# A change to a kernel

A Trainium2 kernel in Tile. Each change is traced through the code before it is run; then its result is given, and at the end why.

## The inputs

From the reference program:

~~~python
D_MODEL = 2048
BATCH = 1
SEQ = 512
DEPTH = 1
HEAD_DIM = 64
Q_BLOCK = 128
RMS_EPS = 1e-6
MASK_VALUE = -1e30
ALIBI_MAX_EXP = 8.0
FOX_HEADS = 7
NSA_HEADS = 8
NSA_KV_GROUPS = 2
NSA_CMP_LEN = 32
NSA_CMP_STRIDE = 16
NSA_SEL_BLOCK = 64
NSA_TOP_N = 16
NSA_WINDOW = 512
NSA_FORCE_SCORE = 1e4
DIL_CONFIGS = ((128, 1), (512, 4), (2048, 16))
DIL_HEADS_PER_GROUP = 3
DIL_HEADS = DIL_HEADS_PER_GROUP * len(DIL_CONFIGS)
DIFF_HEADS = 4
DIFF_QK_DIM = 64
DIFF_V_DIM = 2 * DIFF_QK_DIM
MIX_WIDTH = (FOX_HEADS + NSA_HEADS + DIL_HEADS) * HEAD_DIM + DIFF_HEADS * DIFF_V_DIM
D_FF = ((8 * D_MODEL + 3 * 256 - 1) // (3 * 256)) * 256
NSA_KV = NSA_KV_GROUPS * HEAD_DIM
N_IN = sum(w for _, w in IN_SPLITS)
kernel_name = 'hybrid_parallel_head_decoder'
_drawn_inputs = setup_inputs
def setup_inputs(seed: int = 0) -> dict:
    key = jax.random.key(seed)
    ks = jax.random.split(key, 18)
    D = D_MODEL
    def nrm(k, shape, scale):
        return jax.random.normal(k, shape, jnp.float32) * scale
    return {
        'x': nrm(ks[0], (BATCH, SEQ, D), 1.0),
        'c': nrm(ks[1], (BATCH, D), 1.0),
        'ada_w': nrm(ks[2], (DEPTH, D, 6 * D), 0.5 * D ** -0.5),
        'ada_b': nrm(ks[3], (DEPTH, 6 * D), 0.02),
        'norm_mix_g': 1.0 + nrm(ks[4], (DEPTH, D), 0.02),
        'norm_ffn_g': 1.0 + nrm(ks[5], (DEPTH, D), 0.02),
        'w_in': nrm(ks[6], (DEPTH, D, N_IN), D ** -0.5),
        'fox_f_bias': 3.0 + nrm(ks[7], (DEPTH, FOX_HEADS), 0.5),
        'nsa_cmp_w1': nrm(ks[8], (DEPTH, 2, NSA_CMP_LEN * HEAD_DIM, HEAD_DIM), (NSA_CMP_LEN * HEAD_DIM) ** -0.5),
        'nsa_cmp_w2': nrm(ks[9], (DEPTH, 2, HEAD_DIM, HEAD_DIM), 1.5 * HEAD_DIM ** -0.5),
        'nsa_cmp_pos': nrm(ks[10], (DEPTH, 2, NSA_CMP_LEN, HEAD_DIM), 0.1),
        'diff_lambda': nrm(ks[11], (DEPTH, 4, DIFF_QK_DIM), 0.1),
        'diff_subln_g': 1.0 + nrm(ks[12], (DEPTH, DIFF_V_DIM), 0.02),
        'w_out': nrm(ks[13], (DEPTH, MIX_WIDTH, D), MIX_WIDTH ** -0.5),
        'ffn_w_gate': nrm(ks[14], (DEPTH, D, D_FF), D ** -0.5),
        'ffn_w_up': nrm(ks[15], (DEPTH, D, D_FF), D ** -0.5),
        'ffn_w_down': nrm(ks[16], (DEPTH, D_FF, D), D_FF ** -0.5),
        'final_norm_g': 1.0 + nrm(ks[17], (D,), 0.02),
    }
def setup_inputs(seed=0):
    import zlib
    import numpy as np
    out = dict(_drawn_inputs(seed))
    spreads = {}
    factors = {'norm_mix_g': 8.0,
     'norm_ffn_g': 8.0,
     'fox_f_bias': 3.723,
     'nsa_cmp_pos': 8.0,
     'diff_lambda': 4.813,
     'diff_subln_g': 42.997,
     'final_norm_g': 8.208}
    for name, (base, spread) in spreads.items():
        noise = np.random.default_rng([zlib.crc32(name.encode()), seed]).standard_normal(out[name].shape)
        drawn = base * np.exp(spread * noise) if base else spread * noise
        out[name] = __import__('jax').numpy.asarray(drawn.astype(out[name].dtype))
    for name, factor in factors.items():
        out[name] = (out[name] * factor).astype(out[name].dtype)
    return out
~~~

## The kernel

This version passes the check below. Parts that the changes do not touch are left out, as marked.

~~~python
import math
from collections import deque
from contextlib import ExitStack
import numpy as np
import concourse.bass as bass
import concourse.tile as tile
from concourse import mybir
from concourse._compat import with_exitstack
from concourse.masks import make_identity
F32 = mybir.dt.float32
F32R = mybir.dt.float32r
AF = mybir.ActivationFunctionType
OP = mybir.AluOpType
AX = mybir.AxisListType
S, D, DFF, NIN = 512, 2048, 5632, 5919
KT = D // 128
TB = S // 128
HD = 64
EPS = 1e-6
DBG = None
NEG = -1e30
FOX_Q, FOX_K, FOX_V, FOX_F = 0, 448, 896, 1344
NSA_Q, CMP_K, GATE = 1351, 1863, 2631
DIL_Q, DIL_K, DIL_V = 2655, 3231, 3807
DIFF_Q, DIFF_K, DIFF_V = 4383, 4895, 5407
NSA_SLOPE = [float(np.float32(2.0 ** (-8.0 * h / 8))) for h in range(1, 9)]
DIL_SLOPE = [float(np.float32(2.0 ** (-8.0 * h / 9))) for h in range(1, 10)]
DIFF_SLOPE = [float(np.float32(2.0 ** (-8.0 * h / 4))) for h in range(1, 5)]
LAM_INIT = 0.8 - 0.6 * math.exp(-0.0)
class Stream:
    def __init__(self, nc, pool, raw_bufs, split_bufs):
        self.nc, self.pool = nc, pool
        self.items, self.loaded, self.his, self.los, self.pos = [], 0, 0, 0, 0
        self.rb, self.sb = raw_bufs, split_bufs
    def add(self, nk, ncol, parts, views=None, patch=None, use=None, keep=False):
        self.items.append(dict(nk=nk, ncol=ncol, parts=parts, views=views, patch=patch, use=use, keep=keep))
    def load(self, n):
        nc = self.nc
        while self.loaded < min(n, len(self.items)):
            it = self.items[self.loaded]
            raw = self.pool.tile([128, 512], F32, name="wraw", tag="wraw", bufs=self.rb)
            for r0, src in it.get("rows", ()):
                nc.sync.dma_start(raw[r0:r0 + 64], src)
            dst = raw[:, 0:it["nk"] * it["ncol"]].rearrange("p (k c) -> p k c", k=it["nk"])
            for c0, w, src in it["parts"]:
                nc.sync.dma_start(dst[:, :, c0:c0 + w], src)
            it["raw"] = raw
            self.loaded += 1
    def split_hi(self, n):
        nc = self.nc
        while self.his < min(n, len(self.items)):
# ... lines 52 to 55 left out
            else:
                it["hi"] = self.pool.tile([128, 512], F32R, name="whi", tag="whi", bufs=self.sb)
# ... lines 58 to 63 left out
    def split_lo(self, n):
        nc = self.nc
        self.split_hi(n)
        while self.los < min(n, len(self.items)):
            it = self.items[self.los]
            raw = it.pop("raw")
            if not it["use"]:
                it["lo"] = self.pool.tile([128, 512], F32R, name="wlo", tag="wlo", bufs=self.sb)
                w = it["nk"] * it["ncol"]
                for of, to in it["views"] or [(lambda t: t[:, 0:w],) * 2]:
                    nc.vector.tensor_tensor(to(it["lo"]), of(raw), to(it["hi"]).bitcast(F32), OP.subtract)
# ... lines 75 to 77 left out
            self.load(self.los + self.rb - it["keep"])
    def get(self):
        while True:
            it = self.items[self.pos]
            self.split_lo(self.pos + 1)
            self.pos += 1
            if not it["use"]:
                return it.pop("hi"), it.pop("lo"), it["nk"], it["ncol"]
    def ahead(self):
        n, p, q = 0, self.pos, self.pos
        while p < len(self.items) and n < self.sb - 2:
            if not self.items[p]["use"]:
                n, q = n + 1, p
            p += 1
        self.split_lo(q)
        self.split_hi(p)
class Pump:
    def __init__(self, width, held, base):
        self.width, self.held, self.base = width, held, base
        self.waiting, self.active, self.chain = deque(), [], deque(maxlen=6)
        self.now, self.credit, self.n, self.ended = 0.0, 0.0, 0, {0}
    def add(self, prep, steps, after=0, chained=False, wait=0.0):
        self.n += 1
        self.waiting.append(dict(prep=prep, steps=steps, n=self.n, after=after, chained=chained, wait=wait, done=0,
                                 due=0.0))
        return self.n
    def prepare(self, n):
        for u in list(self.waiting)[0:n]:
            if u["prep"]:
                u["prep"]()
                u["prep"], u["due"] = None, self.now + u["wait"]
    def may(self, u, due):
        if due and u["due"] > self.now:
            return False
        if u["chained"]:
            c = list(self.chain)
            if u in c:
                c = c[0:c.index(u)]
            if c and c[-1]["done"] <= u["done"]:
                return False
            for start, end, n in self.held:
                if u["done"] == start and sum(1 for v in c if start < v["done"] <= end) >= n:
                    return False
        return True
    def step(self, due=False):
        self.prepare(3)
        for u in self.active:
            if self.may(u, due):
                break
        else:
            for u in self.waiting:
                if u["chained"] or u["after"] in self.ended:
                    break
            else:
                u = None
            if not u or len(self.active) >= self.width or u["after"] not in self.ended or not self.may(u, due):
                return bool(self.active) and not due and self.force()
            self.waiting.remove(u)
            self.active.append(u)
            if u["chained"]:
                self.chain.append(u)
        self.go(u)
        return True
    def force(self):
        raise RuntimeError("attention's steps wait for each other")
    def go(self, u):
        try:
            cost, wait = next(u["steps"])
        except StopIteration as e:
            cost, wait = e.value
            self.active.remove(u)
            self.ended.add(u["n"])
        u["done"] += 1
        if u["n"] in self.ended:
            u["done"] = 99
        self.now += cost
        u["due"] = self.now + wait
        self.credit -= cost + self.base
    def run(self, us, ratio):
        self.now += us
        self.credit = min(self.credit + us * ratio, 1.5)
        while self.credit > 0 and self.step(True):
            pass
    def until(self, n):
        while n not in self.ended and self.step():
            pass
    def drain(self):
        while self.step():
            pass
BASE = 0.5
FOX_DIL = [("f0", "f1"), ("f2", "f3"), ("f4", "f5"), ("f6", "d2"), ("d0", "d1"), ("d3", "d4"), ("d6", "d7"), ("d5", "d8")]
def _cols(which, head):
    base = {"qf": FOX_Q, "kf": FOX_K, "vf": FOX_V, "qd": DIL_Q, "kd": DIL_K, "vd": DIL_V}[which + head[0]]
    return (HD, base + HD * int(head[1]))
PROJ = [([("k", 0), ("k", 1), ("k", 2)], [(384, FOX_K)]), ([("v", 0), ("v", 1), ("v", 2)], [(384, FOX_V)])]
PROJ += [([("q", p), ("k", p), ("v", p)], [_cols(w, h) for w in "qkv" for h in FOX_DIL[p]]) for p in range(3, 8)]
PROJ += [([("q", 8 + h), ("k", 8 + h), ("v", 8 + h)],
          [(128, DIFF_Q + 128 * h), (128, DIFF_K + 128 * h), (128, DIFF_V + 128 * h)]) for h in range(4)]
OUT_GROUPS = [(0, 3), (3, 3), (6, 3), (9, 3), (12, 4)]
FFN_CHUNKS = [range(4 * i, min(4 * i + 4, DFF // 256)) for i in range(6)]
FFN_ORDER = []
for _i, _ch in enumerate(FFN_CHUNKS):
    FFN_ORDER += [("gu", p) for p in _ch if _i == 0 or p != _ch[0]]
    if _i + 1 < len(FFN_CHUNKS):
        FFN_ORDER.append(("gu", FFN_CHUNKS[_i + 1][0]))
    FFN_ORDER.append(("down", [f for p in _ch for f in (2 * p, 2 * p + 1)], _i + 1 == len(FFN_CHUNKS)))
@with_exitstack
def block_kernel(ctx: ExitStack, tc: tile.TileContext, a, out):
# ... lines 186 to 189 left out
    const = ctx.enter_context(tc.tile_pool(name="const", bufs=1))
    dram = ctx.enter_context(tc.tile_pool(name="dram", bufs=1, space=bass.MemoryType.DRAM))
    psum = ctx.enter_context(tc.tile_pool(name="psum", bufs=1, space=bass.MemoryType.PSUM))
    main = ctx.enter_context(tc.tile_pool(name="main", bufs=1))
    ms = Stream(nc, main, 8, 6)
    before_ffn = ctx.enter_context(ExitStack())
    qk_pool = before_ffn.enter_context(tc.tile_pool(name="qk", bufs=1))
    def bank(tag, bufs=1):
        return psum.tile([128, 512], F32, name="ps_" + tag, tag=tag, bufs=bufs)
    def acc_bank():
        return bank("acc", 3)
    def mm(o, l, r, start, stop):
        nc.tensor.matmul(o, l, r, start=start, stop=stop)
    def mm3(o, lh, ll, rh, rl, first, last):
        mm(o, lh, rh, first, False)
        mm(o, lh, rl, False, False)
        mm(o, ll, rh, False, last)
    def rows(src, r0, nk, c0, ncol, ld):
        return bass.AP(tensor=src.tensor, offset=src.offset + r0 * ld + c0,
                       ap=[[ld, 128], [128 * ld, nk], [1, ncol]])
    early = ctx.enter_context(ExitStack())
    start_pool = early.enter_context(tc.tile_pool(name="start", bufs=1))
    def uv_tile(pool):
        return pool.tile([128, S], F32, name="uv", tag="uv", bufs=2)
# ... lines 214 to 217 left out
    QK_BUFS = 14
    def qk_tile():
        return qk_pool.tile([128, S], F32, name="qk", tag="qk", bufs=QK_BUFS)
    xn = []
    def x_load():
        t, g = divmod(len(xn), 4)
        xt = qk_tile()
        nc.sync.dma_start(xt, x[0, t * 128:(t + 1) * 128, 512 * g:512 * g + 512])
        xn.append(xt)
    for _ in range(QK_BUFS):
# ... lines 228 to 231 left out
    wf = const.tile([128, KT, 7], F32, name="wf")
    nc.scalar.dma_start(wf, rows(w_in, 0, KT, FOX_F, 7, NIN))
    fb = const.tile([128, 7], F32, name="fb")
    nc.scalar.dma_start(fb, a["fox_f_bias"][0:1, :].to_broadcast([128, 7]))
    nc.scalar.dma_start(lv, a["diff_lambda"])
    gsub = const.tile([128, 1], F32, name="gsub")
    nc.scalar.dma_start(gsub, a["diff_subln_g"].rearrange("l p -> p l"))
    ident = const.tile([128, 128], F32, name="ident")
    make_identity(nc, ident)
    ones = const.tile([128, 128], F32, name="ones")
    nc.vector.memset(ones, 1.0)
    esel = const.tile([128, 2], F32, name="esel")
# ... lines 244 to 246 left out
    def iota(t, pattern, base, cm):
        nc.gpsimd.iota(t, pattern=pattern, base=base, channel_multiplier=cm,
                       allow_small_or_imprecise_dtypes=True)
    def keep(t, pattern, base, cm, fill):
        nc.gpsimd.affine_select(t, t, pattern=pattern, compare_op=OP.is_ge, fill=fill, base=base,
                                channel_multiplier=cm)
    tri = const.tile([128, 128], F32, name="tri")
    nc.gpsimd.memset(tri, 0.0)
    keep(tri, [[-1, 128]], 0, 1, NEG)
    triu = const.tile([128, 128], F32, name="triu")
    nc.gpsimd.memset(triu, 1.0)
    keep(triu, [[1, 128]], 0, -1, 0.0)
    Tc = const.tile([128, TB, 32], F32, name="Tc")
    iota(Tc, [[-1024, TB], [128, 32]], 248, -8)
    keep(Tc, [[128, TB], [-16, 32]], -31, 1, NEG)
    rv = const.tile([128, TB], F32, name="rv")
# ... lines 263 to 268 left out
    pb = bank("pt", 2)
    nc.tensor.transpose(pb[:, 0:16], ce, ident[0:16, 0:16])
    ccol = const.tile([128, 16], F32, name="ccol")
    nc.vector.tensor_copy(ccol, pb[:, 0:16])
    pb = bank("pt", 2)
    nc.tensor.transpose(pb[:, 0:128], vecs, ident)
    vcol = const.tile([128, 128], F32, name="vcol")
    nc.vector.tensor_copy(vcol, pb[:, 0:128])
    b1p = const.tile([128, 2, 16], F32, name="b1p")
    nc.vector.tensor_scalar(b1p[:, 0], vcol[:, 16:32], 1.0, None, op0=OP.add)
    nc.vector.tensor_scalar(b1p[:, 1], vcol[:, 64:80], 1.0, None, op0=OP.add)
    A1 = const.tile([128, 16], F32, name="A1")
    H1 = const.tile([128, 16], F32, name="H1")
    G1 = const.tile([128, 16], F32, name="G1")
    A2 = const.tile([128, 16], F32, name="A2")
    H2 = const.tile([128, 16], F32, name="H2")
    def lam_col():
        nc.vector.tensor_tensor(lm, lv[:, 0:4:2], lv[:, 1:4:2], OP.mult)
        ls = const.tile([1, 2], F32, name="ls")
        nc.vector.tensor_reduce(ls, lm, axis=AX.X, op=OP.add)
        nc.scalar.activation(ls, ls, AF.Exp)
        nl = const.tile([1, 2], F32, name="nl")
# ... lines 291 to 293 left out
        pb = bank("pt", 2)
        mm(pb[:, 0:2], ones[0:1, :], nl, True, True)
        nlam = const.tile([128, 1], F32, name="nlam")
# ... lines 297 to 300 left out
    ADA_BUFS = 6
    ada_r = []
    def ada_load():
        n = len(ada_r)
        if n < 64:
            kp, sec, jq = n // 8, 1 - n % 2, (n % 8) // 2
            t = start_pool.tile([128, 4, 256], F32, name="adar", tag="adar", bufs=ADA_BUFS)
            nc.sync.dma_start(t, rows(ada_w, 512 * jq, 4, sec * D + 256 * kp, 256, 6 * D))
            ada_r.append(t)
    xT = start_pool.tile([128, KT, S], F32, name="xT")
    xTd = [dram.tile([128, S], F32, name=f"xTd{k}") for k in range(KT)]
    ssq = const.tile([128, TB, 4], F32, name="ssq")
    rs1 = const.tile([128, TB], F32, name="rs1")
# ... lines 314 to 332 left out
    def rstd_of(ss, n):
        nc.vector.tensor_scalar(ss, ss, 1.0 / n, EPS, op0=OP.mult, op1=OP.add)
        nc.scalar.activation(ss, ss, AF.Sqrt)
        nc.vector.reciprocal(ss, ss)
    rstd_of(rs1, D)
    rb = start_pool.tile([128, S], F32, name="rb")
    pb = bank("pt", 2)
# ... lines 340 to 346 left out
    def u_tiles(k):
        uh[k] = main.tile([128, S], F32R, name="uh", tag="uh", bufs=KT)
        ul[k] = main.tile([128, S], F32R, name="ul", tag="ul", bufs=KT)
    def u_hi(pool, k, src, rb, A, H):
        u_tiles(k)
        v = uv_tile(pool)
        nc.vector.scalar_tensor_tensor(v, src, A[:, k:k + 1], rb, op0=OP.mult, op1=OP.mult)
        nc.scalar.activation(uh[k], v, AF.Identity, bias=H[:, k:k + 1])
        return lambda: nc.vector.scalar_tensor_tensor(ul[k], v, H[:, k:k + 1], uh[k].bitcast(F32), op0=OP.add,
                                                      op1=OP.subtract)
    def ada_do(kp):
        pb = bank("pv")
        ac = start_pool.tile([128, 256], F32, name="ac", tag="ac", bufs=1)
# ... lines 360 to 373 left out
        R = start_pool.tile([128, 256], F32, name="R", tag="R", bufs=1)
        nc.scalar.copy(R, pb[:, 0:256])
        pb = bank("pv")
# ... lines 377 to 386 left out
    mixd = [dram.tile([128, S], F32, name=f"mixd{i}") for i in range(16)]
    cumd = dram.tile([8, S], F32, name="cumd")
    wdd = dram.tile([9, S], F32, name="wdd")
    G2 = {}
    mh, ml = [None] * 16, [None] * 16
    def ada_chunks():
        late = []
        def piece(sec, q, j, box):
            def use(raw):
                if j == 0:
                    box["acc"] = const.tile([128, 512], F32, name="aacc", tag="aacc", bufs=2)
                    nc.vector.tensor_scalar(box["acc"], raw, ccol[:, 0:1], None, op0=OP.mult)
                else:
                    nc.vector.scalar_tensor_tensor(box["acc"], raw, ccol[:, j:j + 1], box["acc"], op0=OP.mult, op1=OP.add)
                if j == 3 and late:
                    late.pop()()
                if j == 15:
                    late.append(lambda: finish(sec, q, box["acc"]))
            return use
# ... lines 406 to 430 left out
    spare = [lambda: bank("pt", 2)]
    ada_more = ada_chunks()
    def add_ada(n):
        for _ in range(n):
            f = next(ada_more, None)
            if f:
                f()
    def mix_use(k):
        def use(raw):
            mh[k] = main.tile([128, S], F32R, name="uh", tag="uh", bufs=KT)
            ml[k] = main.tile([128, S], F32R, name="ul", tag="ul", bufs=KT)
            if 7 <= k < 12:
                r = slice(64 if k == 7 else 0, 128)
                nc.vector.tensor_tensor(raw[r], raw[r], mix_w.pop()[r], OP.mult)
            nc.scalar.copy(mh[k], raw)
            nc.vector.tensor_tensor(ml[k], raw, mh[k].bitcast(F32), OP.subtract)
        return use
    mix_w = []
    def mix_items(k):
        if 7 <= k < 12:
            r = (2 * k - 15, 2 * k - 14)
            ms.add(1, 512, [], use=mix_w.append, keep=True)
            ms.items[-1]["rows"] = [(64 * i, wdd[h:h + 1, :].to_broadcast([64, S])) for i, h in enumerate(r) if h >= 0]
        ms.add(1, 512, [(0, 512, mixd[k][:, None, :])], use=mix_use(k))
    def main_items():
        n = 0
        for names, cols in PROJ:
            for k in range(KT):
                c0, ps = 0, []
                for w, c in cols:
                    ps.append((c0, w, rows(w_in, 128 * k, 1, c, w, NIN)))
                    c0 += w
                ms.add(1, 384, ps)
                add_ada(k % 8 < 6)
                while names is PROJ[-1][0] and n < k - 5:
                    mix_items(n)
                    n += 1
        for d0, nd in OUT_GROUPS:
            for k in range(KT):
                ms.add(1, 128 * nd, [(0, 128 * nd, rows(a["w_out"], 128 * k, 1, 128 * d0, 128 * nd, D))])
                while d0 == 0 and n < min(12, k + 11):
                    mix_items(n)
                    n += 1
                add_ada(1)
        for chunk in FFN_ORDER:
            if chunk[0] == "gu":
                for k in range(KT):
                    ms.add(1, 512, [(0, 256, rows(a["ffn_w_gate"], 128 * k, 1, 256 * chunk[1], 256, DFF)),
                                    (256, 256, rows(a["ffn_w_up"], 128 * k, 1, 256 * chunk[1], 256, DFF))])
                    add_ada(chunk[1] > 0)
            else:
                for dc in range(4):
                    for f in chunk[1]:
                        ms.add(1, 512, [(0, 512, rows(a["ffn_w_down"], 128 * f, 1, 512 * dc, 512, D))])
    def f_patch(k):
        def patch(hi, lo):
            if lo is None:
                nc.scalar.copy(hi[:, 280:287], wf[:, k, :])
                return
            nc.vector.tensor_tensor(lo[:, 280:287], wf[:, k, :], hi[:, 280:287].bitcast(F32), OP.subtract)
        return patch
    def start_banks():
        return [acc_bank() for _ in range(3)] + [bank("sc", 2), bank("sc", 2), bank("pt", 2), bank("pt", 2)]
# ... lines 494 to 505 left out
    part = {1: [], 2: []}
# ... lines 507 to 514 left out
    def ada_step():
        while plan and plan[0][0] <= slot[0]:
            next(plan.popleft()[1])
        slot[0] += 1
# ... lines 519 to 547 left out
    att = att_stack.enter_context(tc.tile_pool(name="att", bufs=1))
    cmp_k, cmp_v, slc_k, slc_vT, win_k, win_vT, gfT = part[1]
    nsa_q, fox_q = part[2][0:4], part[2][4:7]
    T8 = att.tile([128, 512], F32, name="T8")
    iota(T8, [[8, 512]], -8 * 384, -8)
    keep(T8, [[-1, 512]], 384, 1, NEG)
    T0 = att.tile([128, 256], F32, name="T0")
# ... lines 555 to 557 left out
    T1 = att.tile([128, 128], F32, name="T1")
    iota(T1, [[32, 128]], 0, -32)
    keep(T1, [[-1, 128]], 0, 1, NEG)
    T2 = att.tile([128, 128], F32, name="T2")
# ... lines 562 to 565 left out
    def att_tile(tag, bufs, shape=(128, 512)):
        return att.tile(list(shape), F32, name="at_" + tag, tag=tag, bufs=bufs)
    def v_tile():
        return att_tile("v", 5)
    def b_tile():
        return att_tile("b", 4)
    def stage_tile():
        return att_tile("stage", 2)
    pump = Pump(6, [(0, 2, 2), (2, 3, 2)], BASE)
    def unit(subs, pv, cols, start=True, stop=True, weight=None, extra=None, fin=None, save=()):
# ... lines 576 to 598 left out
        for i, h, b in save:
            nc.gpsimd.tensor_copy(dmx[:, h, b:b + 1], st[:, i:i + 1])
            nc.gpsimd.tensor_copy(dzz[:, h, b:b + 1], st[:, 4 + i:5 + i])
        yield 0, 2.4 + 1.7e-3 * n
        pts = []
        for i, sb in enumerate(subs):
            m = sb["n"]
            pb = bank("pt", 2)
            for j in range(m // 128):
                nc.tensor.transpose(pb[:, 128 * j:128 * j + 128], ps[i][:, 128 * j:128 * j + 128], ident)
            pt = att_tile("pT", 4)
            (nc.vector.tensor_copy if i and m > 128 else nc.scalar.copy)(pt[:, 0:m], pb[:, 0:m])
            pts.append(pt)
        yield 0.9e-3 * n, 1.3
        if "o" not in pv:
            pv["o"] = bank("pv")
        o = pv["o"]
        for j in range(max(sb["n"] for sb in subs) // 128):
            for i, sb in enumerate(subs):
                h, nb = sb["half"], sb["n"] // 128
                if j < nb:
                    mm(o[64 * h:64 * h + 64, cols], sb["v"](j), pts[i][:, 128 * j:128 * j + 128],
                       start and j == 0, stop and j == nb - 1)
        if extra:
            extra(o)
# ... lines 624 to 638 left out
        for h, m, _ in heads:
            nc.scalar.dma_start(mixd[m // 2][64 * (m % 2):64 * (m % 2) + 64, :], sg[64 * h:64 * h + 64, :])
    def prep_once(f):
        done = []
        def g():
            if not done:
                done.append(1)
                f()
        return g
    G = att_tile("G", 1, (128, TB, 24))
    cq8 = att_tile("cq8", 1, (128, TB, 7))
    def gates():
        pb = bank("pt", 2)
# ... lines 652 to 679 left out
        pb = bank("pt", 2)
# ... lines 681 to 685 left out
        pb = bank("pt", 2)
# ... lines 687 to 692 left out
    def turn(src, dst):
        pb = bank("pt", 2)
        for j in range(TB):
            nc.tensor.transpose(pb[:, 128 * j:128 * j + 128], src[:, 128 * j:128 * j + 128], ident)
        nc.vector.tensor_copy(dst, pb)
        yield from ()
        return 0.44, 0
# ... lines 700 to 716 left out
    def compress():
        pb = bank("pt", 2)
        nc.tensor.transpose(pb[:, 0:32], cp, ident[0:32, 0:32])
        pos = att_tile("pos", 1, (128, 32))
# ... lines 721 to 723 left out
                for r in range(2):
                    eng = nc.scalar.copy if r else nc.vector.tensor_copy
                    eng(tk2[s][64 * r:64 * r + 64, 256 * g:256 * g + 256], src[64 * g:64 * g + 64, r:S:2])
        yield 0.1, 2.5
        pb = bank("sc", 2)
        for j in range(16):
            for s in range(2):
                rhs = tk2[s].rearrange("p (g i) -> p g i", g=2)[:, :, j:j + 241:8]
                mm(pb[64 * s:64 * s + 64, 0:62], w1t[s][j // 8][:, 64 * (j % 8):64 * (j % 8) + 64], rhs, j == 0, j == 15)
        yield 2.5, 0
        for j in range(16):
            for s in range(2):
# ... lines 736 to 754 left out
        pb = bank("sc", 2)
        mm(pb[:, 0:62], w2d, xg[0:64, 0:62], True, True)
        nc.vector.tensor_copy(kcT[:, :, 0:31], pb[:, 0:62].rearrange("p (g c) -> p g c", g=2))
        pb = bank("sc", 2)
# ... lines 759 to 807 left out
    def alibi(slopes, T):
        tiles = []
        def prep():
            for sl in slopes:
                t = b_tile()
                n = T.shape[-1]
                nc.gpsimd.tensor_scalar(t[:, 0:n], T, sl, None, op0=OP.mult)
                tiles.append(t)
        return tiles, prep_once(prep)
    def nsa_pair(t):
        tiles, prep = alibi([NSA_SLOPE[t], NSA_SLOPE[4 + t]], T8)
        pv = {}
# ... lines 820 to 827 left out
                def extra(o, t=t, cols=cols):
                    for s in range(2):
                        mm(o[64 * s:64 * s + 64, cols], vc4[32 * t:32 * t + 32, s, :], pTc[32 * t:32 * t + 32, s, cols],
                           False, True)
# ... lines 832 to 838 left out
    pd = {(w, p): dram.tile([128, S], F32, name=f"pd_{w}{p}") for w in "qkv" for p in range(12)}
    PERM = (None, 4, 16)
    def order_of(p, half):
        if p >= 8 or FOX_DIL[p][half][0] == "f":
            return 0
        return int(FOX_DIL[p][half][1]) // 3
    def permuted(eng, dst, src, g):
        if g == 0:
            eng(dst, src)
        else:
            eng(dst.rearrange("p (r m) -> p r m", r=PERM[g]), src.rearrange("p (m r) -> p r m", r=PERM[g]))
    def keep_tile(key, pb):
        t = qk_tile()
        g = [order_of(key[1], s) for s in range(2)]
        if g[0] == g[1]:
            permuted(nc.scalar.copy, t, pb, g[0])
        else:
            for s in range(2):
                r = slice(64 * s, 64 * s + 64)
                permuted(nc.scalar.copy, t[r], pb[r], g[s])
        nc.scalar.dma_start(pd[key], t)
    dmx = att_tile("dmx", 1, (128, 9, TB))
    dzz = att_tile("dzz", 1, (128, 9, TB))
    def fetch(p, box):
        def prep():
            for w in "qkv":
                box[w] = qk_tile()
                nc.sync.dma_start(box[w], pd[w, p])
        return prep_once(prep)
    def turn_box(box):
        box["vn"] = v_tile()
        return (yield from turn(box["v"], box["vn"]))
    def add_pair(p):
        box, pv = {}, {}
        pump.add(fetch(p, box), turn_box(box), wait=5.0)
        heads = [(h[0], int(h[1])) for h in FOX_DIL[p]]
        C = [None, None]
        for i in range(TB):
            cols = slice(128 * i, 128 * i + 128)
            subs, bs, save = [], [None, None], []
            def prep(i=i, bs=bs):
                for s, (kind, h) in enumerate(heads):
                    if kind == "f":
                        if C[s] is None:
                            C[s] = att_tile("c", 2)
                            nc.sync.dma_start(C[s], cumd[h:h + 1, :].to_broadcast([128, S]))
                        n = 128 * (i + 1)
                        t = b_tile()
                        nc.gpsimd.tensor_scalar(t[:, 0:n], C[s][:, 0:n], cq8[:, i, h:h + 1], None, op0=OP.add)
                        nc.gpsimd.tensor_tensor(t[:, n - 128:n], t[:, n - 128:n], tri, OP.add)
                        bs[s] = t
                    else:
                        if C[s] is None:
                            T = (T0, T1, T2)[h // 3]
                            C[s] = b_tile()
                            nc.gpsimd.tensor_scalar(C[s][:, 0:T.shape[-1]], T, DIL_SLOPE[h], None, op0=OP.mult)
                        bs[s] = C[s]
# ... lines 896 to 917 left out
    def dil_weights():
        def turned(src, g):
            pb = bank("pt", 2)
            for b in range(TB):
                nc.tensor.transpose(pb[0:3, 128 * b:128 * b + 128], src[:, 3 * g:3 * g + 3, b], ident)
            if g == 0:
                return pb[0:3], lambda t: t[0:3]
            r = (None, 4, 16)[g]
            return pb[0:3].rearrange("p (r m) -> p r m", r=r), lambda t: t[0:3].rearrange("p (m r) -> p r m", r=r)
# ... lines 927 to 951 left out
    def diff_units(h):
        tiles, prep = alibi([DIFF_SLOPE[h]], T8)
        pv, box = {}, {}
        pump.add(fetch(8 + h, box), turn_box(box), wait=5.0)
        def one(i):
            n = 128 * (i + 1)
            cols = slice(128 * i, 128 * i + 128)
            st = att_tile("st", 8, (128, 12))
            ps = []
            for s in range(2):
                r = slice(64 * s, 64 * s + 64)
                pb = bank("sc", 2)
                mm(pb[:, 0:n], box["q"][r, cols], box["k"][r, 0:n], True, True)
                p = att_tile("p", 4)
                nc.vector.tensor_tensor_reduce(p[:, 0:n], pb[:, 0:n], tiles[0][:, 384 - 128 * i:512], 1.0, -3e38, OP.add,
                                               OP.max, accum_out=st[:, s:s + 1])
                ps.append(p)
            nc.vector.tensor_scalar(st[:, 2:4], st[:, 0:2], -0.125, None, op0=OP.mult)
            yield 3.4e-3 * n, 1.2 + 2.4e-3 * n
            for s in range(2):
                nc.scalar.activation(ps[s][:, 0:n], ps[s][:, 0:n], AF.Exp, bias=st[:, 2 + s:3 + s], scale=0.125,
                                     accum_out=st[:, 4 + s:5 + s])
            nc.vector.reciprocal(st[:, 6:8], st[:, 4:6])
            nc.vector.tensor_tensor(st[:, 7:8], st[:, 7:8], nlam, OP.mult)
            p = ps[0][:, 0:n]
            nc.vector.tensor_scalar(p, p, st[:, 6:7], None, op0=OP.mult)
            nc.vector.scalar_tensor_tensor(p, ps[1][:, 0:n], st[:, 7:8], p, op0=OP.mult, op1=OP.add)
            yield 0, 2.6 + 4e-3 * n
            pb = bank("pt", 2)
            for j in range(i + 1):
                nc.tensor.transpose(pb[:, 128 * j:128 * j + 128], p[:, 128 * j:128 * j + 128], ident)
            pt = att_tile("pT", 4)
            nc.scalar.copy(pt[:, 0:n], pb[:, 0:n])
            yield 0.9e-3 * n, 1.3
            if "o" not in pv:
                pv["o"] = bank("pv")
            o = pv["o"]
            for j in range(i + 1):
                mm(o[:, cols], pt[:, 128 * j:128 * j + 128], box["vn"][:, 128 * j:128 * j + 128], j == 0, j == i)
            if i == TB - 1:
                pv["s"] = stage_tile()
                nc.scalar.copy(pv["s"], o)
            return 1.7e-3 * n, 0
        def norm():
            o = pv["s"]
            ss = att_tile("oss", 2, (128, TB))
            for i in range(TB):
                jk = att_tile("jk", 1, (128, 128))
                nc.scalar.activation(jk, o[:, 128 * i:128 * i + 128], AF.Square, accum_out=ss[:, i:i + 1])
            rstd_of(ss, 128)
            for i in range(TB):
                oi = o[:, 128 * i:128 * i + 128]
                nc.vector.tensor_scalar(oi, oi, ss[:, i:i + 1], None, op0=OP.mult)
            yield 0, 5
            pb = bank("pt", 2)
            for i in range(TB):
                nc.tensor.transpose(pb[:, 128 * i:128 * i + 128], o[:, 128 * i:128 * i + 128], ident)
            sg = stage_tile()
            nc.scalar.activation(sg, pb, AF.Copy, scale=gsub)
            nc.scalar.dma_start(mixd[12 + h], sg)
            return 0.44, 0
        for i in range(TB):
            last = pump.add(prep, one(i), 0, True, 1.5)
        return pump.add(None, norm(), last)
    def weights_still(bk, rh, rl, ntile, done, ratio, want=None):
        k = 0
        while k < KT:
            if want:
                want(k)
            hi, lo, nk, ncol = ms.get()
            for kk in range(nk):
                for n in range(ntile):
                    b = slice(ncol * kk + 128 * n, ncol * kk + 128 * n + 128)
                    mm3(bk[n], hi[:, b], lo[:, b], rh[k], rl[k], k == 0, k == KT - 1)
                    if n == 0 and kk == 0:
                        ms.ahead()
                    if k == KT - 1:
                        done(n, bk[n])
                    pump.run(0.65, ratio)
                k += 1
    def data_still(bk, lh, ll, ks, done, by_tile):
        def one(t, n, hi, lo):
            b = slice(128 * t, 128 * t + 128)
            mm3(bk[t], lh[ks[n]][:, b], ll[ks[n]][:, b], hi, lo, n == 0, n == len(ks) - 1)
            if n == len(ks) - 1:
                done(t, bk[t])
        if by_tile:
            ws = [ms.get()[0:2] for _ in ks]
            for t in range(TB):
                for n in range(len(ks)):
                    one(t, n, *ws[n])
            return
        for n in range(len(ks)):
            hi, lo, _, _ = ms.get()
            for t in range(TB):
                one(t, n, hi, lo)
                if t == 0:
                    ms.ahead()
    RATIO = 1.1
    for p in range(3):
        nc.scalar.dma_start(pd["q", p], fox_q[p])
    diff_end = [0] * 4
    def attend(g):
        if g == 1:
            for p in range(3):
                add_pair(p)
        elif 2 <= g < 7:
            add_pair(g + 1)
            if g == 6:
                dilw.append(pump.add(None, dil_weights()))
        elif g >= 7:
            diff_end[g - 7] = diff_units(g - 7)
    dilw = []
    for g, (keys, _) in enumerate(PROJ):
        weights_still([acc_bank() for _ in range(3)], uh, ul, 3, lambda n, pb: keep_tile(keys[n], pb), RATIO,
                      want=lambda k: attend(g - 1) if k == 5 else None)
        if g == 9:
            pump.until(dilw[0])
    mraw = {}
    def mix_late(k):
        if k == 5:
            attend(10)
        for i in range(4):
            if i not in mraw and (diff_end[i] and diff_end[i] in pump.ended or k >= 12 + i) and (i < 2 or i - 2 in mraw and mraw[i - 2] is None):
                pump.until(diff_end[i])
                t = att_tile("c", 2)
                nc.gpsimd.dma_start(t, mixd[12 + i])
                mraw[i] = (t, k)
            if mraw.get(i) and (k >= mraw[i][1] + 4 or k >= 12 + i - 2):
                mix_use(12 + i)(mraw[i][0])
                mraw[i] = None
    held = []
    weights_still([acc_bank() for _ in range(3)], mh, ml, 3, lambda n, pb: held.append(pb), 1.3, want=mix_late)
    pump.drain()
    if DBG: DBG(nc, mixd=mixd, wdd=wdd)
    before_ffn.close()
    ffn = ctx.enter_context(tc.tile_pool(name="ffn", bufs=1))
    nat = ffn.tile([128, TB, D], F32, name="nat")
    g2b = ffn.tile([128, D], F32, name="g2b")
    G2["g2"] = g2b
    ht_stack = ExitStack()
    htp = ht_stack.enter_context(tc.tile_pool(name="ht", bufs=1))
    rb2 = htp.tile([128, S], F32, name="rb2")
    sacc = htp.tile([128, S], F32, name="sacc")
    hT = [htp.tile([128, S], F32, name=f"hT{d}") for d in range(KT)]
# ... lines 1097 to 1099 left out
    turn_no = [0]
    def next_four():
        turn_no[0] += 1
        if turn_no[0] % 2:
            spare[0] = acc_bank
            return [bank("sc", 2), bank("sc", 2), bank("pt", 2), bank("pt", 2)]
        spare[0] = lambda: bank("sc", 2)
        return [acc_bank(), acc_bank(), acc_bank(), bank("pv")]
    def out_done(d0):
        def done(n, pb):
            d = d0 + n
            nc.vector.scalar_tensor_tensor(hT[d], pb, G1[:, d:d + 1], hT[d], op0=OP.mult, op1=OP.add)
            if d == 0:
                nc.scalar.activation(sacc, hT[d], AF.Square)
                return
            sq = ffn.tile([128, S], F32, name="tmp", tag="tmp", bufs=4)
            nc.scalar.activation(sq, hT[d], AF.Square)
            if d == KT - 1:
                last_sq.append(sq)
                nc.scalar.activation(rb2[:, 0:1], ones[:, 0:1], AF.Sqrt)
            else:
                nc.vector.tensor_tensor(sacc, sacc, sq, OP.add)
        return done
    last_sq = []
    def natural(t, g):
        pb = spare[0]()
        for j in range(4):
            nc.tensor.transpose(pb[:, 128 * j:128 * j + 128], hT[4 * g + j][:, 128 * t:128 * t + 128], ident)
        nc.scalar.copy(nat[:, t, 512 * g:512 * g + 512], pb)
        yield from ()
        return 0.44, 0
    def first_out(k):
        if 4 <= k < 7:
            out_done(0)(k - 4, held[k - 4])
    turned = 0
    for d0, nd in OUT_GROUPS[1:]:
        weights_still(next_four(), mh, ml, nd, out_done(d0), 0.2, want=first_out if d0 == 3 else None)
        pump.drain()
        if 4 * turned + 4 <= d0 + nd < KT:
            for t in range(TB):
                pump.add(None, natural(t, turned))
            turned += 1
    rs2 = htp.tile([128, TB], F32, name="rs2")
    dg2 = uv_tile(htp).rearrange("p (t c) -> p t c", t=TB)
    pb = bank("pt", 2)
    for t in range(TB):
        b = slice(128 * t, 128 * t + 128)
        mm(pb[:, 2 * t:2 * t + 2], sacc[:, b], ones[:, 0:2], True, False)
        mm(pb[:, 2 * t:2 * t + 2], last_sq[0][:, b], ones[:, 0:2], False, True)
# ... lines 1149 to 1152 left out
    spare[0] = acc_bank
# ... lines 1154 to 1164 left out
    def u_next(k):
        if k + 2 < KT:
            second[k + 2] = u_hi(htp, k + 2, hT[k + 2], rb2, A2, H2)
        if k + 1 < KT:
            second[k + 1]()
    hid = {}
    hid_pool = [None]
    def gu_done(p, bk):
        def done(n, pb):
            if n < 2:
                return
            i = n - 2
            s = ffn.tile([128, S], F32, name="tmp", tag="tmp", bufs=4)
            nc.scalar.activation(s, bk[i], AF.Silu)
            nc.vector.tensor_tensor(s, s, pb, OP.mult)
            h = hid_pool[0].tile([128, S], F32R, name="hh", tag="hh", bufs=10)
            l = hid_pool[0].tile([128, S], F32R, name="hl", tag="hl", bufs=10)
            nc.scalar.copy(h, s)
            nc.vector.tensor_tensor(l, s, h.bitcast(F32), OP.subtract)
            hid[2 * p + i] = (h, l)
        return done
    gfb = []
    fss = ffn.tile([128, TB, 4], F32, name="fss")
    frs = ffn.tile([128, TB], F32, name="frs")
    def down_done(dc, last):
        def done(t, pb):
            cs = slice(512 * dc, 512 * dc + 512)
            s = ffn.tile([128, S], F32, name="tmp", tag="tmp", bufs=4)
            nc.vector.tensor_tensor(s, pb, g2b[:, cs], OP.mult)
            nc.vector.tensor_tensor(nat[:, t, cs], nat[:, t, cs], s, OP.add)
            if last:
                j = ffn.tile([128, S], F32, name="tmp", tag="tmp", bufs=4)
                nc.scalar.activation(j, nat[:, t, cs], AF.Square, accum_out=fss[:, t, dc:dc + 1])
                (nc.gpsimd if dc < 3 else nc.vector).tensor_tensor(nat[:, t, cs], nat[:, t, cs], gfb[dc], OP.mult)
                if dc == 3:
                    r = frs[:, t:t + 1]
                    nc.vector.tensor_reduce(r, fss[:, t, :], axis=AX.X, op=OP.add)
                    rstd_of(r, D)
                    for q in range(2):
                        c2 = slice(1024 * q, 1024 * q + 1024)
                        if q:
                            nc.vector.tensor_scalar(nat[:, t, c2], nat[:, t, c2], r, None, op0=OP.mult)
                        else:
                            nc.scalar.activation(nat[:, t, c2], nat[:, t, c2], AF.Copy, scale=r)
                        (nc.sync if q else nc.gpsimd).dma_start(out[0, 128 * t:128 * t + 128, c2], nat[:, t, c2])
        return done
    for step in FFN_ORDER:
        if step[0] == "gu":
            bk = next_four()
            done = gu_done(step[1], bk)
            if hid_pool[0] is None:
# ... lines 1216 to 1218 left out
                hid_pool[0] = ctx.enter_context(tc.tile_pool(name="hid", bufs=1))
# ... lines 1220 to 1223 left out
        else:
            hh = {f: hid[f][0] for f in step[1]}
            hl = {f: hid[f][1] for f in step[1]}
            if step[2]:
                for dc in range(4):
                    gfb.append(main.tile([128, S], F32, name="gfb", tag="uh", bufs=KT))
# ... lines 1230 to 1234 left out
_INS = ['x', 'c', 'ada_w', 'ada_b', 'norm_mix_g', 'norm_ffn_g', 'w_in', 'fox_f_bias', 'nsa_cmp_w1', 'nsa_cmp_w2',
        'nsa_cmp_pos', 'diff_lambda', 'diff_subln_g', 'w_out', 'ffn_w_gate', 'ffn_w_up', 'ffn_w_down', 'final_norm_g']
def kernel(**inputs):
# ... lines 1238 to 1241 left out
    for name in _INS:
        v = np.ascontiguousarray(inputs[name])
        arrays[f"in_{name}_dram"] = v
        aps[name] = nc.dram_tensor(f"in_{name}_dram", v.shape, mybir.dt.from_np(v.dtype), kind="ExternalInput").ap()
    out = nc.dram_tensor("out_0_dram", (1, S, D), F32, kind="ExternalOutput").ap()
# ... lines 1247 to 1251 left out
~~~

## The check

Each version is built for the chip and then run in the instruction-level simulator with its race detector on. The run must end, and the outputs must be finite and agree with the reference within bounds. A version can fail by a data race, a semaphore race, a deadlock, NaN or inf, wrong values, a read of memory that it has not written, or a refusal by the build. The simulator fills memory that was never written with NaN and refuses most reads of bytes that still belong to an earlier tile. Tile gives a tile its slot at its first write; tiles of one tag take their slots in the order in which the code first writes them, while other ready work may be reordered; a deadlock over slots is found when the kernel is built.

## Change 1, to the kernel above

~~~diff
--- before.py
+++ after.py
@@ -113,12 +113,14 @@
             c = list(self.chain)
             if u in c:
                 c = c[0:c.index(u)]
-            if c and c[-1]["done"] <= u["done"]:
+            if c and (c[-1]["done"] <= u["done"] or due and u["done"] == 0 and c[-1]["done"] == 1 and c[-1]["due"] > self.now):
                 return False
             for start, end, n in self.held:
                 if u["done"] == start and sum(1 for v in c if start < v["done"] <= end) >= n:
                     return False
         return True
+    def more(self):
+        return any(u["chained"] for u in self.waiting)
     def step(self, due=False):
         self.prepare(3)
         for u in self.active:
@@ -153,9 +155,9 @@
         self.now += cost
         u["due"] = self.now + wait
         self.credit -= cost + self.base
-    def run(self, us, ratio):
+    def run(self, us, ratio, most=1.5):
         self.now += us
-        self.credit = min(self.credit + us * ratio, 1.5)
+        self.credit = min(self.credit + us * ratio, most)
         while self.credit > 0 and self.step(True):
             pass
     def until(self, n):
@@ -165,6 +167,7 @@
         while self.step():
             pass
 BASE = 0.5
+TAIL_RATIO = 1.1
 FOX_DIL = [("f0", "f1"), ("f2", "f3"), ("f4", "f5"), ("f6", "d2"), ("d0", "d1"), ("d3", "d4"), ("d6", "d7"), ("d5", "d8")]
 def _cols(which, head):
     base = {"qf": FOX_Q, "kf": FOX_K, "vf": FOX_V, "qd": DIL_Q, "kd": DIL_K, "vd": DIL_V}[which + head[0]]
@@ -173,7 +176,9 @@
 PROJ += [([("q", p), ("k", p), ("v", p)], [_cols(w, h) for w in "qkv" for h in FOX_DIL[p]]) for p in range(3, 8)]
 PROJ += [([("q", 8 + h), ("k", 8 + h), ("v", 8 + h)],
           [(128, DIFF_Q + 128 * h), (128, DIFF_K + 128 * h), (128, DIFF_V + 128 * h)]) for h in range(4)]
-OUT_GROUPS = [(0, 3), (3, 3), (6, 3), (9, 3), (12, 4)]
+EARLY_K = 14
+OUT_GROUPS = [(0, 3, 0, EARLY_K), (3, 2, 0, EARLY_K), (0, 3, EARLY_K, KT), (3, 2, EARLY_K, KT), (5, 3, 0, KT), (8, 4, 0, KT),
+              (12, 4, 0, KT)]
 FFN_CHUNKS = [range(4 * i, min(4 * i + 4, DFF // 256)) for i in range(6)]
 FFN_ORDER = []
 for _i, _ch in enumerate(FFN_CHUNKS):
@@ -465,13 +470,13 @@
                 while names is PROJ[-1][0] and n < k - 5:
                     mix_items(n)
                     n += 1
-        for d0, nd in OUT_GROUPS:
-            for k in range(KT):
+        for d0, nd, ka, kb in OUT_GROUPS:
+            for k in range(ka, kb):
                 ms.add(1, 128 * nd, [(0, 128 * nd, rows(a["w_out"], 128 * k, 1, 128 * d0, 128 * nd, D))])
-                while d0 == 0 and n < min(12, k + 11):
+                while n < min(12, k + 11):
                     mix_items(n)
                     n += 1
-                add_ada(1)
+                add_ada(d0 != 5 or k > 2)
         for chunk in FFN_ORDER:
             if chunk[0] == "gu":
                 for k in range(KT):
@@ -609,7 +614,7 @@
             pt = att_tile("pT", 4)
             (nc.vector.tensor_copy if i and m > 128 else nc.scalar.copy)(pt[:, 0:m], pb[:, 0:m])
             pts.append(pt)
-        yield 0.9e-3 * n, 1.3
+        yield 0.9e-3 * n, 2.0
         if "o" not in pv:
             pv["o"] = bank("pv")
         o = pv["o"]
@@ -724,7 +729,7 @@
                 for r in range(2):
                     eng = nc.scalar.copy if r else nc.vector.tensor_copy
                     eng(tk2[s][64 * r:64 * r + 64, 256 * g:256 * g + 256], src[64 * g:64 * g + 64, r:S:2])
-        yield 0.1, 2.5
+        yield 0.1, 6
         pb = bank("sc", 2)
         for j in range(16):
             for s in range(2):
@@ -848,7 +853,7 @@
         else:
             eng(dst.rearrange("p (r m) -> p r m", r=PERM[g]), src.rearrange("p (m r) -> p r m", r=PERM[g]))
     def keep_tile(key, pb):
-        t = qk_tile()
+        t = att_tile("kt", 3)
         g = [order_of(key[1], s) for s in range(2)]
         if g[0] == g[1]:
             permuted(nc.scalar.copy, t, pb, g[0])
@@ -863,7 +868,7 @@
         def prep():
             for w in "qkv":
                 box[w] = qk_tile()
-                nc.sync.dma_start(box[w], pd[w, p])
+                nc.gpsimd.dma_start(box[w], pd[w, p])
         return prep_once(prep)
     def turn_box(box):
         box["vn"] = v_tile()
@@ -982,7 +987,7 @@
                 nc.tensor.transpose(pb[:, 128 * j:128 * j + 128], p[:, 128 * j:128 * j + 128], ident)
             pt = att_tile("pT", 4)
             nc.scalar.copy(pt[:, 0:n], pb[:, 0:n])
-            yield 0.9e-3 * n, 1.3
+            yield 0.9e-3 * n, 2.0
             if "o" not in pv:
                 pv["o"] = bank("pv")
             o = pv["o"]
@@ -1013,22 +1018,19 @@
         for i in range(TB):
             last = pump.add(prep, one(i), 0, True, 1.5)
         return pump.add(None, norm(), last)
-    def weights_still(bk, rh, rl, ntile, done, ratio, want=None):
-        k = 0
-        while k < KT:
+    def weights_still(bk, rh, rl, ntile, done, ratio, want=None, ks=(0, KT)):
+        for k in range(*ks):
             if want:
                 want(k)
-            hi, lo, nk, ncol = ms.get()
-            for kk in range(nk):
-                for n in range(ntile):
-                    b = slice(ncol * kk + 128 * n, ncol * kk + 128 * n + 128)
-                    mm3(bk[n], hi[:, b], lo[:, b], rh[k], rl[k], k == 0, k == KT - 1)
-                    if n == 0 and kk == 0:
-                        ms.ahead()
-                    if k == KT - 1:
-                        done(n, bk[n])
-                    pump.run(0.65, ratio)
-                k += 1
+            hi, lo, _, _ = ms.get()
+            for n in range(ntile):
+                b = slice(128 * n, 128 * n + 128)
+                mm3(bk[n], hi[:, b], lo[:, b], rh[k], rl[k], k == 0, k == KT - 1)
+                if n == 0:
+                    ms.ahead()
+                if k == KT - 1:
+                    done(n, bk[n])
+                pump.run(0.65, ratio, 3.0 if k >= KT - 3 else 1.5)
     def data_still(bk, lh, ll, ks, done, by_tile):
         def one(t, n, hi, lo):
             b = slice(128 * t, 128 * t + 128)
@@ -1068,20 +1070,28 @@
         if g == 9:
             pump.until(dilw[0])
     mraw = {}
-    def mix_late(k):
-        if k == 5:
+    def mix_late(step):
+        if step == 5:
             attend(10)
         for i in range(4):
-            if i not in mraw and (diff_end[i] and diff_end[i] in pump.ended or k >= 12 + i) and (i < 2 or i - 2 in mraw and mraw[i - 2] is None):
-                pump.until(diff_end[i])
-                t = att_tile("c", 2)
-                nc.gpsimd.dma_start(t, mixd[12 + i])
-                mraw[i] = (t, k)
-            if mraw.get(i) and (k >= mraw[i][1] + 4 or k >= 12 + i - 2):
+            if i not in mraw and (i < 2 or mraw.get(i - 2) == 0):
+                if step >= (8 + i if i < 2 else 2 * EARLY_K):
+                    pump.until(diff_end[i])
+                if diff_end[i] in pump.ended:
+                    t = att_tile("c", 2)
+                    nc.gpsimd.dma_start(t, mixd[12 + i])
+                    mraw[i] = (t, step)
+            if mraw.get(i) and step >= min(mraw[i][1] + 3, 2 * EARLY_K):
                 mix_use(12 + i)(mraw[i][0])
-                mraw[i] = None
-    held = []
-    weights_still([acc_bank() for _ in range(3)], mh, ml, 3, lambda n, pb: held.append(pb), 1.3, want=mix_late)
+                mraw[i] = 0
+    held = [acc_bank() for _ in range(3)]
+    weights_still(held, mh, ml, 3, None, TAIL_RATIO, want=mix_late, ks=(0, EARLY_K))
+    while pump.more():
+        pump.step()
+    held += [bank("sc", 2), bank("sc", 2)]
+    weights_still(held[3:5], mh, ml, 2, None, TAIL_RATIO, want=lambda k: mix_late(EARLY_K + k), ks=(0, EARLY_K))
+    while mraw.get(3) != 0:
+        mix_late(2 * EARLY_K)
     pump.drain()
     if DBG: DBG(nc, mixd=mixd, wdd=wdd)
     before_ffn.close()
@@ -1129,16 +1139,25 @@
         yield from ()
         return 0.44, 0
     def first_out(k):
-        if 4 <= k < 7:
-            out_done(0)(k - 4, held[k - 4])
+        if k < 1:
+            for n in range(5):
+                out_done(0)(n, held[n])
+    for bk, part in ((held[0:3], OUT_GROUPS[2]), (held[3:5], OUT_GROUPS[3])):
+        weights_still(bk, mh, ml, len(bk), lambda n, pb: None, 0, ks=part[2:4])
     turned = 0
-    for d0, nd in OUT_GROUPS[1:]:
-        weights_still(next_four(), mh, ml, nd, out_done(d0), 0.2, want=first_out if d0 == 3 else None)
+    for d0, nd, _, _ in OUT_GROUPS[4:]:
+        if d0 == 5:
+            spare[0] = lambda: bank("sc", 2)
+            bk = [bank("pt", 2), bank("pt", 2), bank("pv")]
+        else:
+            bk = next_four()
+        weights_still(bk, mh, ml, nd, out_done(d0), 0.4, want=first_out if d0 == 5 else None)
         pump.drain()
-        if 4 * turned + 4 <= d0 + nd < KT:
+        while 4 * turned + 4 <= d0 + nd < KT:
             for t in range(TB):
                 pump.add(None, natural(t, turned))
             turned += 1
+    turn_no[0] = 0
     rs2 = htp.tile([128, TB], F32, name="rs2")
     dg2 = uv_tile(htp).rearrange("p (t c) -> p t c", t=TB)
     pb = bank("pt", 2)
~~~

### Trace

1. Hunks in order.
- `may` gains a due-only refusal. `more` is new. `run` takes `most`. `TAIL_RATIO` is added.
- `OUT_GROUPS` becomes seven 4-tuples with `EARLY_K = 14`. `main_items` follows it and drops three `add_ada` calls.
- Three yield waits grow.
- `keep_tile` moves from tag `qk` to att tag `kt`, 3 buffers. `fetch` moves to the gpsimd queue.
- `weights_still` takes `ks`. `mix_late` gets new thresholds and marks completion with 0.
- Five held banks are used: `acc` x3 and `sc` x2. The tail phases, `first_out`, the bank choice for d0=5, the `natural` loop and `turn_no[0] = 0` change.

2. Does the stream order match its consumption? Items are d0=0 k0..13 (384 columns), d0=3 k0..13 (256), d0=0 k14,15, d0=3 k14,15, then 5/3, 8/4 and 12/4 over all k. The calls are `ks=(0, EARLY_K)` with 3 tiles, then 2 tiles, then `part[2:4]` = (14,16) for both, then `OUT_GROUPS[4:]`. Columns 0-2, 3-4, 5-7, 8-11 and 12-15 cover 16. Every item has nk=1, so dropping the `kk` loop loses nothing. The orders match.

3. Do the mix items keep their place? The last projection reaches n=10 at k=15 (`n < k - 5`). Output k=0 adds item 10 and k=1 adds item 11. Later groups find n=12 and add none. Every mh up to 11 is queued well before its k.

4. Does accumulation survive the split passes? `mm3` starts at k=0 only and stops at k=15 only. Each of the five outputs owns one bank, so no other start clears its bits: the Trainium skill's PSUM page limits a `first_mm` clear to the one bank. `done=None` is reached only if k equals 15, and the early passes end at 13.

5. Can attention still want `sc` while two `sc` banks are held? `while pump.more(): pump.step()` empties the chained units from `waiting`. A unit leaves `waiting` in the same call that runs `self.go(u)`. For diff units that first step holds both `bank("sc", 2)` uses. The later steps use `pt` and `pv`, and `norm` uses `pt`. The compress and cmp stages precede these. Slots are therefore free when held[3:5] is first written. With 2 units in stages 1..2 the held rule blocks the head, but an active unit may then step, so the loop progresses.

6. Are mh[12] and mh[13] present? i=0 is forced by step 8 and used by step 11; i=1 is forced by step 9 and used by step 12. Their matmuls come at k=12 and 13. For i=2,3 the closing `while mraw.get(3) != 0: mix_late(2 * EARLY_K)` forces `until`, loads, and converts in the same iteration because 28 >= 28. mh[14] and mh[15] are traced before ks (14,16). A marker of 0 is falsy, so no conversion repeats.

7. Is i=3 loaded too soon? `self.ended` begins as `{0}` and `diff_end = [0] * 4`. The old guard `diff_end[i] and` is gone. diff_end[3] is set by `attend(10)` at step 5, before that call's loop. A premature load needs `mraw.get(1) == 0` at step 3 or 4, hence mraw[1] set at step 0 or 1, hence head 1's norm ended by then. If it did, `mixd[15]` would be read before any write.

8. How near is that? Head 1 is added at g=9, k=5. One group gives 48 x 0.65 x 1.1 = 34.3 of credit. A diff head costs about 6e-3 x 1280 + 16 x 0.5 = 15.7, plus the turn and norm, about 18. With no backlog head 1 would finish within g=10. With backlog, `until(dilw[0])` drives credit negative and postpones it. The backlog depends on costs in unit, nsa_pair and add_pair, partly left out. The hazard is real in the text, but its reach cannot be established from printed lines.

9. `keep_tile`: kt has 3 slots. Each tile is written by ScalarE copies and read by one DMA to `pd[key]`, then freed. `dst` and `pb` shapes are unchanged. The fetch on gpsimd is a plain fp32 copy, legal there, and the dependency through `pd` is Tile's. The qk tag now has fewer users, so slot demand falls. The att pool grows by 6 KiB per partition; the whole total cannot be formed.

10. Bank use for d0=5: `bk` is pt, pt, pv with `spare` = sc. `first_out(0)` runs as `want(0)` before `ms.get()`, so all five held banks are read before a spare `sc` is written. The pump was drained, so pt and pv are free. Then d0=8 takes sc, sc, pt, pt with spare acc, and d0=12 takes acc x3, pv with spare sc. `turn_no` is 2 before the reset, even either way.

11. `natural`: after d0=5, 4 <= 8 and 8 <= 8 queue groups 0 and 1, whose hT[0..7] are done. After d0=8 group 2 is queued. d0=12 gives 16, not below KT, leaving group 3 to later lines as before. hT[0..4] are updated in order from `sacc` at d=0 onward.

12. Are G1 and A2/H2 ready? 32 output items precede `first_out`, against 20 before, so G1 has more pieces behind it. Across the output groups 77 pieces are added rather than 80. The projections give 132, so 209 stand by the FFN, against 192 plus four for three sections of 64, if `ada_chunks` (partly left out) has that shape. The spare bank before d0=5 is pt, free between pump steps.

13. Rebinding `part`: its printed uses, `part[1]` and `part[2]`, precede the loop. `may`'s new refusal requires `due`, so `until` and `drain` are not held by it.

14. Weighing. Order, banks, accumulation and the forced waits close. The riskiest access is the load of `mixd[12 + i]` for i=3: at step 5 and later it is closed by `attend(10)` running first, but at steps 3 and 4 only by pump timing that the printed lines do not fix. If that timing runs ahead, the first failure would be a read of a never-written DRAM tile. The att growth is a smaller open point. No fault is certain, so the forecast leans narrowly to a pass.

Verdict before the run: it passes the check (chance of passing: 56 in 100).

### Result

The version produced NaN or inf.

~~~text
NonfiniteError: mixd15_349 has 65536 nan elements, 100%
~~~

## Trying a fix

Step 7 found this fault. `mixd15_349` is `mixd[12 + i]` at i=3, and 65536 is 128 x 512, the whole unwritten tile. The initial 0 in `diff_end[3]` matches `self.ended = {0}`, so the repair must restore the dropped nonzero test there.

~~~diff
--- before.py
+++ after.py
@@ -1078,5 +1078,5 @@
                 if step >= (8 + i if i < 2 else 2 * EARLY_K):
                     pump.until(diff_end[i])
-                if diff_end[i] in pump.ended:
+                if diff_end[i] and diff_end[i] in pump.ended:
                     t = att_tile("c", 2)
                     nc.gpsimd.dma_start(t, mixd[12 + i])
~~~

Before `attend(10)` the initial 0 no longer admits a load. Afterwards `diff_end[3]` names the norm unit, whose end puts the write of `mixd[15]` ahead of the read. The closing loop still loads and converts head 3 if the early passes have not, since `until` ends its real unit. The load now comes later, which shifts the order of tag `c` and `uh` writes; the left-out bank uses, not reached by this message, remain the main risk. Chance of passing: 83 in 100.

The patched version passed the check.

The run bears out step 7: with the truth test back, the NaN is gone and no second fault appears; the patched version was not run on a chip. The patch cures the fault and adds no order beyond what the write of `mixd[15]` needs. It gives up only the premature load of head 3. The printed lines show no second place to mend: `pump.until(diff_end[i])` is reached only from step 8 on, after `attend(10)`.

## Why change 1 failed

Tile takes a dependency from the order in which the code issues the accesses, so a read issued before any write waits for nothing. Before the change, `diff_end[i] and` and `k >= 12 + i`, which comes after step 5, protected these lines. A chip would be harmed: `mix_use(15)` would turn whatever bytes the DRAM tile held into `mh[15]` and `ml[15]` (not run).

The trace in hindsight. Step 7 found the fault. Steps 8 and 14 then left it to timing that "the printed lines do not fix". Step 8's own numbers are right and leaned towards failure: a head costs about 18, and a group gives 34.3 of credit. Head 1 is queued at `g=9`, `k=5`, so 33 runs of that group (about 23.6) and all of `g=10` come before `mix_late(0)`. Whether a backlog uses this up depends partly on unprinted costs, and step 8 gave no figure for it.

Step 6 is false for this run. It says that the closing `while mraw.get(3) != 0` forces head 3. An early load is converted three steps later and sets `mraw[3]` to 0, so the loop exits at once. The step assumed that `mraw[3]` was still unset. Step 14 repeats this when it says that the forced waits close.

Step 14's "No fault is certain" left a removed guard protected by nothing but pump speed. Its "smaller open point", growth of the att pool by 6 KiB, is not touched by the repair, and the patched version has it too.

To carry over. When a change drops a truth test such as `diff_end[i] and` before a membership test, check whether the placeholder value is already in the set, and on which trips the test runs before the real value is assigned. If only a scheduler's speed keeps the bad trip away, weigh the printed cost and credit figures before forecasting a pass.
